# A change to a kernel

A Trainium2 kernel in Tile for eight cores. Each change is traced through the code before it is run; then its result is given, and at the end why.

## The inputs

From the reference program:

~~~python
D_MODEL = 2048
BATCH = 1
SEQ = 256
DEPTH = 1
A_HEADS = 16
A_HEAD_DIM = 128
A_PATTERNS = ((128, 1), (512, 4), (2048, 16))
A_BLOCK = 128
A_WIDTH = A_HEADS * A_HEAD_DIM
B_HEADS = 16
Q_LORA = 512
KV_LORA = 512
QK_NOPE = 128
QK_ROPE = 64
V_HEAD = 128
ROPE_THETA = 10000.0
Q_BLOCK = 128
N_KEYS = 128
N_EXPERTS = N_KEYS * N_KEYS
PEER_HEADS = 8
PEER_QDIM = 256
PEER_TOPK = 16
PEER_CHUNK = 128
LN_EPS = 1e-5
RMS_EPS = 1e-6
ALPHA = (2.0 * DEPTH) ** 0.25
BETA = (8.0 * DEPTH) ** -0.25
NEG = -1e30
IN_SIZES = (A_WIDTH, A_WIDTH, A_WIDTH, Q_LORA, KV_LORA, QK_ROPE, 2 * D_MODEL)
IN_WIDTH = sum(IN_SIZES)
IN_SPLITS = tuple(int(v) for v in np.cumsum(IN_SIZES)[:-1])
kernel_name = 'hybrid_dilated_mla_peer_deepnorm'
~~~

The reference program's inputs, by name, type and shape, before any split over the cores:

~~~text
x: bfloat16 [1, 256, 2048]
w_in: bfloat16 [1, 2048, 11328]
b_gates: bfloat16 [1, 4096]
a_w_out: bfloat16 [1, 2048, 2048]
mla_q_norm: bfloat16 [1, 512]
mla_w_uq: bfloat16 [1, 512, 3072]
mla_kv_norm: bfloat16 [1, 512]
mla_w_ukv: bfloat16 [1, 512, 4096]
mla_w_out: bfloat16 [1, 2048, 2048]
w_out: bfloat16 [1, 2048, 2048]
ln1_g: bfloat16 [1, 2048]
ln1_b: bfloat16 [1, 2048]
peer_w_query: bfloat16 [1, 2048, 2048]
peer_sub_keys_1: bfloat16 [1, 128, 128]
peer_sub_keys_2: bfloat16 [1, 128, 128]
peer_expert_down: bfloat16 [1, 16384, 2048]
peer_expert_up: bfloat16 [1, 16384, 2048]
ln2_g: bfloat16 [1, 2048]
ln2_b: bfloat16 [1, 2048]
~~~

## The kernel

This version passes the check below.

~~~python
import math
import ml_dtypes
import numpy as np
import concourse.bass as bass
import concourse.tile as tile
from concourse import mybir
F32 = mybir.dt.float32
BF = mybir.dt.bfloat16
F16 = mybir.dt.float16
U16 = mybir.dt.uint16
ALU = mybir.AluOpType
AF = mybir.ActivationFunctionType
AX = mybir.AxisListType
GROUPS = [list(range(8))]
ALPHA = 2.0 ** 0.25
KB = 1024
_CORES = ("core_a", "core_b", "hbm")
def input_shard_spec():
    return {
        "a_w_out": (None, None, _CORES),
        "mla_w_uq": (None, None, _CORES),
        "mla_w_ukv": (None, None, _CORES),
        "mla_w_out": (None, None, _CORES),
        "w_out": (None, _CORES, None),
        "peer_w_query": (None, None, _CORES),
        "peer_expert_down": (None, _CORES, None),
        "peer_expert_up": (None, _CORES, None),
    }
def _alibi_tables():
    out = np.zeros((8, 128, 2, 2, 384), dtype=ml_dtypes.bfloat16)
    i = np.arange(256)[:, None]
    j = np.arange(256)[None, :]
    d = i - j
    cnt = ((d >= 0) & (d <= 128)).astype(np.float64)
    cnt += (d >= 0) & (d % 4 == 0)
    cnt += (d >= 0) & (d % 16 == 0)
    for head in range(16):
        slope = 2.0 ** (-8.0 * (head + 1) / 16)
        val = np.where(cnt > 0, -slope * d + np.log(np.maximum(cnt, 0.5)), -1e30)
        hi = val.astype(ml_dtypes.bfloat16)
        lo = np.where(cnt > 0, val - hi.astype(np.float64), 0.0).astype(ml_dtypes.bfloat16)
        for part, m in enumerate((hi, lo)):
            out[head // 2, :, part, head % 2, 0:128] = m[0:128, 0:128]
            out[head // 2, :, part, head % 2, 128:384] = m[128:256, :]
    return out.reshape(8, 128, 1536)
def _rope_table():
    half = 32
    inv = (np.float32(10000.0) ** (-np.arange(half, dtype=np.float32) / half)).astype(np.float32)
    ang = np.arange(256, dtype=np.float32)[:, None] * inv[None, :]
    c = np.cos(ang).T.astype(np.float32)
    s = np.sin(ang).T.astype(np.float32)
    swap = np.zeros((64, 64), np.float32)
    for m in range(64):
        swap[(m + 32) % 64, m] = 1.0
    return np.concatenate(
        [np.concatenate([c, c], 0), np.concatenate([-s, s], 0), swap], 1
    )
def kernel(tc: tile.TileContext, ins: dict, outs: list) -> None:
    nc = tc.nc
    v, sc, te, gp, sy = nc.vector, nc.scalar, nc.tensor, nc.gpsimd, nc.sync
    pid = sy.partition_id()
    pidv = v.partition_id()
    with (
        tc.sbuf_pool(name="arena", bufs=1) as ar,
        tc.sbuf_pool(name="small", bufs=1) as sm,
        tc.sbuf_pool(name="work", bufs=2) as wk,
        tc.psum_pool(name="pmm", bufs=4) as pmm,
        tc.psum_pool(name="plg", bufs=2) as plg,
        tc.psum_pool(name="ptp", bufs=2) as ptp,
    ):
        def at(off, shape, dt, name):
            return ar.tile(shape, dt, name=name, offset=int(off))
        bump = {"p": 36 * KB}
        slots = {}
        def early(shape, dt, name):
            size = int(np.prod(shape[1:])) * mybir.dt.size(dt)
            size = -(-size // 32) * 32
            t = at(bump["p"], shape, dt, name)
            bump["p"] += size
            assert bump["p"] <= 64 * KB, name
            return t
        def early2(shape, dt, name):
            n, offs = slots.setdefault(name, [0, []])
            if n < 2:
                offs.append(bump["p"])
                t = early(shape, dt, f"{name}{n}")
            else:
                t = at(offs[n % 2], shape, dt, f"{name}{n}")
            slots[name][0] += 1
            return t
        def rsqrt(y, x, tmp):
            I32 = mybir.dt.int32
            v.tensor_scalar(tmp.bitcast(I32), x.bitcast(I32), 1, None, op0=ALU.logical_shift_right)
            v.tensor_scalar(y.bitcast(I32), tmp.bitcast(I32), -1.0, 1597463007.0, op0=ALU.mult, op1=ALU.add)
            for _ in range(3):
                v.scalar_tensor_tensor(tmp, y, -0.5, y, op0=ALU.mult, op1=ALU.mult)
                v.tensor_tensor(tmp, tmp, x, op=ALU.mult)
                v.scalar_tensor_tensor(y, tmp, 1.5, y, op0=ALU.add, op1=ALU.mult)
        def mm(name="mm"):
            return pmm.tile([128, 512], F32, name="mm")
        def lg():
            return plg.tile([128, 512], F32, name="lg")
        def xchg(out, in_, **word):
            with tc.collective(replica_groups=GROUPS, shared_outs=[out], sems=1) as cc:
                (s,) = cc.sems
                cc.remote_dma_broadcast_einops(out, in_, remote_sem=s, **word)
                cc.wait_inc(s, 16, acquire=[out])
        class Group:
            def __init__(self, outs):
                self.block = tc.collective(replica_groups=GROUPS, shared_outs=[t[:] for t in outs], sems=len(outs))
                self.cc = self.block.__enter__()
                self.sems = list(self.cc.sems)
            def send(self, out, in_, **word):
                s = self.sems.pop(0)
                self.cc.remote_dma_broadcast_einops(out, in_, remote_sem=s, **word)
                self.cc.wait_inc(s, 16, acquire=[out])
            def close(self):
                self.block.__exit__(None, None, None)
        def load_rows(t, src):
            src = src.rearrange("(k p) c -> p k c", p=128)
            return [lambda k=k: sy.dma_start(out=t[:, k : k + 2], in_=src[:, k : k + 2]) for k in range(0, 16, 2)]
        stack = tc.manual_schedule(
            engines={mybir.EngineType.PE, mybir.EngineType.DVE, mybir.EngineType.Activation, mybir.EngineType.SP}
        )
        stack.__enter__()
        identf = sm.tile([128, 128], F32, name="identf")
        gp.memset(identf[:], 0.0)
        gp.affine_select(
            out=identf[:], in_=identf[:], compare_op=ALU.not_equal, fill=1.0, base=0,
            pattern=[[-1, 128]], channel_multiplier=1,
        )
        identb = sm.tile([128, 128], BF, name="identb")
        identh = sm.tile([128, 128], F16, name="identh")
        onesf = sm.tile([128, 128], F32, name="onesf")
        gp.memset(onesf[:], 1.0 / 2048)
        onesb = sm.tile([128, 2], BF, name="onesb")
        gp.memset(onesb[:], 1.0)
        cmask = sm.tile([128, 128], BF, name="cmask")
        gp.memset(cmask[:], 0.0)
        gp.affine_select(
            out=cmask[:], in_=cmask[:], compare_op=ALU.is_ge, fill=-1e30, base=0,
            pattern=[[-1, 128]], channel_multiplier=1,
        )
        iota16 = sm.tile([128, 16], F16, name="iota16")
        gp.iota(iota16[:], pattern=[[1, 16]], base=0, channel_multiplier=0, allow_small_or_imprecise_dtypes=True)
        xn = at(0, [128, 8, 512], BF, "xn")
        xs = ins["x"][0].rearrange("(c j) (a d) -> a j c d", j=32, a=4)
        for a in range(4):
            (sy if a % 2 == 0 else sc).dma_start(out=xn[32 * a : 32 * a + 32], in_=xs[a])
        w_in = ins["w_in"][0]
        def load_win(t, col, eng=sy):
            src = w_in[:, col].rearrange("(a b j q) c -> a q j b c", a=4, b=8, q=2)
            for a in range(4):
                for q in range(2):
                    eng.dma_start(out=t[32 * a : 32 * a + 32, :, q, :], in_=src[a, q])
        wc = at(96 * KB, [128, 8, 2, 128], BF, "wc")
        load_win(wc[:], bass.ds(pid * 128 + 6144, 128))
        wkr = at(100 * KB, [128, 8, 2, 64], BF, "wkr")
        wqk = [at((102 + 8 * m) * KB, [128, 8, 2, 256], BF, f"wqk{m}") for m in range(2)]
        wv = at(118 * KB, [128, 8, 2, 256], BF, "wv")
        wg = [at((126 + 8 * m) * KB, [128, 8, 2, 256], BF, f"wg{m}") for m in range(2)]
        vrow = sm.tile([4, 128], BF, name="vrow")
        nrow = sm.tile([8, 128], BF, name="nrow")
        gp.dma_start(out=nrow[0:4, :], in_=ins["mla_q_norm"][0].rearrange("(k p) -> k p", k=4))
        gp.dma_start(out=nrow[4:8, :], in_=ins["mla_kv_norm"][0].rearrange("(k p) -> k p", k=4))
        load_win(wkr[:], slice(7168, 7232), gp)
        load_win(wqk[0][:], bass.ds(pid * 256, 256))
        lrow = sm.tile([32, 256], BF, name="lrow")
        for n, nm in enumerate(("ln1_g", "ln1_b", "ln2_g", "ln2_b")):
            sy.dma_start(
                out=lrow[8 * n : 8 * n + 8, :].rearrange("b (a i) -> b a i", a=4),
                in_=ins[nm][0].rearrange("(a b i) -> b a i", a=4, b=8),
            )
        for hf in range(2):
            sy.dma_start(
                out=vrow[2 * hf : 2 + 2 * hf, :],
                in_=ins["b_gates"][0][bass.ds(pid * 256 + 2048 * hf, 256)].rearrange("(m p) -> m p", m=2),
            )
        load_win(wqk[1][:], bass.ds(pid * 256 + 2048, 256))
        load_win(wv[:], bass.ds(pid * 256 + 4096, 256))
        ed = ins["peer_expert_down"][0].rearrange("(e c j) (a d) -> e a j c d", c=4, j=32, a=4)
        EdT, nats = {}, {}
        def load_ed(et):
            nat = at((152, 156, 184, 188, 152, 156, 184, 188, 96, 118, 122, 152, 156, 184, 188, 96)[et] * KB, [128, 4, 512], BF, f"nat{et}")
            for a in range(4):
                sy.dma_start(out=nat[32 * a : 32 * a + 32], in_=ed[et, a])
            nats[et] = nat
        abias = at(149 * KB, [128, 1536], BF, "abias")
        ab_d = nc.inline_tensor(_alibi_tables(), name="c_alibi")
        sy.dma_start(out=abias[:], in_=ab_d[:][bass.ds(pid, 1)].rearrange("o p f -> (o p) f"))
        uq = at(142 * KB, [128, 4, 384], BF, "uq")
        sy.dma_start(out=uq[:], in_=ins["mla_w_uq"][0].rearrange("(k p) c -> p k c", p=128))
        rope_d = nc.inline_tensor(_rope_table(), name="c_rope")
        rope = early([64, 576], F32, "rope")
        sy.dma_start(out=rope[:], in_=rope_d[:])
        ropec, ropes, swp = rope[:, 0:256], rope[:, 256:512], rope[:, 512:576]
        krows = sm.tile([128, 2, 128], BF, name="krows")
        for m in range(2):
            sy.dma_start(out=krows[:, m, :], in_=ins[f"peer_sub_keys_{m + 1}"][0])
        load_ed(0)
        ukv = at(145 * KB, [128, 4, 512], BF, "ukv")
        sy.dma_start(out=ukv[:], in_=ins["mla_w_ukv"][0].rearrange("(k p) c -> p k c", p=128))
        load_win(wg[0][:], bass.ds(pid * 256 + 7232, 256))
        load_ed(1)
        load_win(wg[1][:], bass.ds(pid * 256 + 7232 + 2048, 256))
        awo = at(64 * KB, [128, 16, 256], BF, "awo")
        mwo = at(72 * KB, [128, 16, 256], BF, "mwo")
        wout = at(80 * KB, [128, 2, 2048], BF, "wout")
        wq = at(88 * KB, [128, 8, 2, 256], BF, "wq")
        wq_s = ins["peer_w_query"][0].rearrange("(a b j q) c -> a j b (q c)", a=4, b=8, q=2)
        first = load_rows(awo, ins["a_w_out"][0]) + load_rows(mwo, ins["mla_w_out"][0])
        after = {
            3: [
                lambda k=k, q=q: sy.dma_start(
                    out=wout[:, k, q : q + 512], in_=ins["w_out"][0][128 * k : 128 * k + 128, q : q + 512]
                )
                for q in range(0, 2048, 512)
                for k in range(2)
            ],
            5: [
                lambda a=a, b=b: sy.dma_start(
                    out=wq[32 * a : 32 * a + 32, b : b + 4].rearrange("p b q c -> p b (q c)"), in_=wq_s[a][:, b : b + 4]
                )
                for a in range(4)
                for b in range(0, 8, 4)
            ],
        }
        for f in first:
            f()
        load_ed(2)
        for f in after[3]:
            f()
        load_ed(3)
        chunks = {"n": 0, "limit": 9}
        def blocks(out, lo, src):
            v.transpose(
                out[:].rearrange("p b t q -> p b (t q)").bitcast(F32)[:, :, lo : lo + 32],
                src.bitcast(F32).rearrange("p (b j) -> p b j", j=32),
            )
        def tr_to(n):
            tr(max(0, n - chunks["n"]))
        def tr(n):
            for _ in range(n):
                et, c = divmod(chunks["n"], 4)
                if et >= chunks["limit"]:
                    return
                if c == 0:
                    EdT[et] = at(4 * et * KB, [128, 8, 128, 2], BF, f"EdT{et}")
                blocks(EdT[et], 32 * c, nats[et][:, c, :])
                chunks["n"] += 1
                if c == 3 and et < 4:
                    load_ed(et + 4)
                    for f in after.get(et + 4, ()):
                        f()
                    if et == 3:
                        for n in range(8, 11):
                            load_ed(n)
                elif c == 3 and et < 9:
                    load_ed(et + 7)
        xT = at(160 * KB, [128, 8, 256, 2], BF, "xT")
        for c in range(8):
            blocks(xT, 32 * c, xn[:, c, :])
        v.tensor_copy(identb[:], identf[:])
        vecs = sm.tile([128, 76], F32, name="vecs")
        pst = ptp.tile([128, 1024], BF, name="tp")
        te.transpose(pst[:, 0:8], nrow[:], identb[0:8, 0:8])
        v.tensor_copy(vecs[:, 68:76], pst[:, 0:8])
        gown = sm.tile([128, 1], F32, name="gown")
        v.tensor_copy(gown[:], vecs[:, bass.ds(pidv + 68, 1)])
        bgh = sm.tile([128, 4], F32, name="bgh")
        TILES = [(b, q) for b in range(8) for q in range(2)]
        def proj(out, w, lo, width):
            for n, (b, q) in enumerate(TILES):
                te.matmul(out, w[:, b, q, lo : lo + width], xT[:, b, :, q], start=n == 0, stop=n == 15)
        csend = early([128, 130], F32, "csend")
        ps = mm()
        proj(ps[:, 0:256], wc, 0, 128)
        sc.activation(csend[:, 0:128].bitcast(F16), ps[:, 0:256], AF.Identity, scale=gown[:, 0:1])
        sqc = early([128, 256], BF, "sqc")
        sc.activation(sqc[:], ps[:, 0:256], AF.Square)
        qT = early([128, 2, 256], F16, "qT")
        kT = early([128, 2, 256], F16, "kT")
        vA = early([128, 2, 256], F16, "vA")
        crecv = early([128, 8, 130], F32, "crecv")
        for hh in range(2):
            ps = mm()
            proj(ps[:, 0:256], wqk[0], 128 * hh, 128)
            sc.activation(qT[:, hh, :], ps[:, 0:256], AF.Copy, scale=128.0 ** -0.5)
            if hh == 1:
                ps = lg()
                for t in range(2):
                    te.matmul(
                        ps[:, t : t + 1], sqc[:, 128 * t : 128 * t + 128], onesb[:, 0:1], start=True, stop=True
                    )
                v.tensor_copy(csend[:, 128:130], ps[:, 0:2])
                xchg(crecv[:], csend[:], repeat="R p f -> S p R f")
                v.tensor_copy(identh[:], identf[:])
                sel16f = sm.tile([128, 16], F32, name="sel16f")
                v.tensor_reduce(
                    sel16f[:], identf[:].rearrange("p (r t) -> p t r", t=16), axis=AX.X, op=ALU.add
                )
                sel16 = sm.tile([128, 16], F16, name="sel16")
                v.tensor_copy(sel16[:], sel16f[:])
                tpv = ptp.tile([128, 1024], BF, name="tp")
                te.transpose(tpv[:, 64:68], vrow[:], identb[0:4, 0:4])
                for q in range(2):
                    te.transpose(tpv[:, 32 * q : 32 * q + 32], lrow[:, q::2], identb[0:32, 0:32])
                v.tensor_scalar(bgh[:], tpv[:, 64:68], 0.5, None, op0=ALU.mult)
                v.tensor_copy(
                    vecs[:, 0:64].rearrange("p (n b q) -> p q n b", n=4, q=2),
                    tpv[:, 0:64].rearrange("p (q n b) -> p q n b", q=2, n=4),
                )
                xown = sm.tile([128, 16, 32], F32, name="xown")
                for it in range(2):
                    for q in range(2):
                        v.tensor_scalar(
                            xown[:].rearrange("p (b q) (i t) -> p q i b t", q=2, i=2)[:, q, it],
                            xT[:, :, bass.ds(pidv * 16 + 128 * it, 16), q], ALPHA, None, op0=ALU.mult,
                        )
        for hh in range(2):
            ps = mm()
            proj(ps[:, 0:256], wqk[1], 128 * hh, 128)
            sc.copy(kT[:, hh, :], ps[:, 0:256])
        for t in range(2):
            ps = mm()
            for n, (b, q) in enumerate(TILES):
                te.matmul(
                    ps[:, 0:256], xT[:, b, 128 * t : 128 * t + 128, q], wv[:, b, q, :], start=n == 0, stop=n == 15
                )
            sc.copy(vA[:, t, :], ps[:, 0:256])
        crec = [crecv[:, r, 0:128].bitcast(F16) for r in range(8)]
        ab = abias[:].rearrange("p (s h c) -> p s h c", s=2, h=2)
        asend = [sm.tile([128, 2, 128], F16, name=f"asend{it}") for it in range(2)]
        bsend = [sm.tile([128, 2, 128], F16, name=f"bsend{it}") for it in range(2)]
        qn = early([128, 2, 256], F16, "qn")
        kn = early([128, 2, 256], F16, "kn")
        qr = early([64, 2, 256], F16, "qr")
        krr = early([64, 256], F16, "krr")
        vB = early([128, 2, 256], F16, "vB")
        rms = early([128, 2, 2], F32, "rms")
        rsc = early([128, 2], F32, "rsc")
        units = [(br, hh, it) for it in range(2) for br in "AB" for hh in range(2)]
        state = {}
        def step1(u):
            br, hh, it = units[u]
            L = 128 * (it + 1)
            tk = slice(128 * it, 128 * it + 128)
            ps = lg()
            m = wk.tile([128, 4], F32, name="sm_m")
            if br == "A":
                lo = 0 if it == 0 else 128
                te.matmul(ps[:, 0:L], qT[:, hh, tk], kT[:, hh, 0:L], start=True, stop=False)
                te.matmul(ps[:, 0:L], identb[:], ab[:, 0, hh, lo : lo + L], start=False, stop=False)
                te.matmul(ps[:, 0:L], identb[:], ab[:, 1, hh, lo : lo + L], start=False, stop=True)
                scale = 1.0
            else:
                te.matmul(ps[:, 0:L], qn[:, hh, tk], kn[:, hh, 0:L], start=True, stop=False)
                te.matmul(ps[:, 0:L], qr[:, hh, tk], krr[:, 0:L], start=False, stop=False)
                te.matmul(ps[:, L - 128 : L], identb[:], cmask[:], start=False, stop=True)
                scale = rsc[:, it : it + 1]
            v.reduce_max(m[:, 0:1], ps[:, 0:L], axis=AX.X)
            v.tensor_scalar(m[:, 1:2], m[:, 0:1], scale, -1.0, op0=ALU.mult, op1=ALU.mult)
            e = early2([128, 256], F32, "sm_e")
            sc.activation(e[:, 0:L], ps[:, 0:L], AF.Exp, bias=m[:, 1:2], scale=scale, accum_out=m[:, 2:3])
            state[u] = [m, e]
        def step2(u):
            br, hh, it = units[u]
            L = 128 * (it + 1)
            m, e = state[u]
            v.reciprocal(m[:, 3:4], m[:, 2:3])
            p = early2([128, 256], F16, "sm_p")
            v.tensor_scalar(p[:, 0:L], e[:, 0:L], m[:, 3:4], None, op0=ALU.mult)
            state[u] = p
        def step3(u):
            br, hh, it = units[u]
            L = 128 * (it + 1)
            p = state[u]
            tp = ptp.tile([128, 1024], F16, name="tp")
            for jt in range(it + 1):
                te.transpose(tp[:, 128 * jt : 128 * jt + 128], p[:, 128 * jt : 128 * jt + 128], identh[:])
            pt = early2([128, 256], F16, "sm_pt")
            sc.copy(pt[:, 0:L], tp[:, 0:L])
            state[u] = pt
        def step4(u):
            br, hh, it = units[u]
            pt = state[u]
            vt = vA if br == "A" else vB
            out = (asend if br == "A" else bsend)[it][:, hh, :]
            ps = mm()
            for jt in range(it + 1):
                te.matmul(
                    ps[:, 0:128], vt[:, jt, 128 * hh : 128 * hh + 128], pt[:, 128 * jt : 128 * jt + 128],
                    start=jt == 0, stop=jt == it,
                )
            v.tensor_copy(out, ps[:, 0:128])
        krf = early([64, 256], F32, "krf")
        qrf = early([64, 512], F32, "qrf")
        rt1 = early([64, 512], F32, "rt1")
        rkb = early([128, 256], F32, "rkb")
        def rope_apply(out, src, w, tmp):
            n = w // 256
            ps = mm()
            te.matmul(ps[0:64, 0:w], swp, src, start=True, stop=True)
            def rest():
                v.tensor_tensor(
                    tmp.rearrange("p (n t) -> p n t", n=n), ps[0:64, 0:w].rearrange("p (n t) -> p n t", n=n),
                    ropes.unsqueeze(1).to_broadcast([64, n, 256]), op=ALU.mult,
                )
                gp.tensor_tensor(
                    src.rearrange("p (n t) -> p n t", n=n), src.rearrange("p (n t) -> p n t", n=n),
                    ropec.unsqueeze(1).to_broadcast([64, n, 256]), op=ALU.mult,
                )
                v.tensor_tensor(out, src, tmp, op=ALU.add)
            later.append(rest)
        def f_kr():
            ps = mm()
            proj(ps[0:64, 0:256], wkr, 0, 64)
            sc.copy(krf[:], ps[0:64, 0:256])
        diag = early([128, 256], F32, "diag")
        def f_rms():
            ss = early([128, 2, 2], F32, "ss")
            v.tensor_reduce(
                ss[:], crecv[:, :, 128:130].rearrange("p (g r) t -> p g t r", g=2), axis=AX.X, op=ALU.add,
            )
            rmt = early([128, 2, 2], F32, "rmt")
            v.tensor_scalar(ss[:], ss[:], 1.0 / 512, 1e-6, op0=ALU.mult, op1=ALU.add)
            flat = lambda t: t[:].rearrange("p a b -> p (a b)")
            rsqrt(flat(rms), flat(ss), flat(rmt))
            v.tensor_scalar(rsc[:], rms[:, 0, :], 192.0 ** -0.5, None, op0=ALU.mult)
            for t in range(2):
                v.tensor_scalar(
                    diag[:, 128 * t : 128 * t + 128], identf[:], rms[:, 1, t : t + 1], 2048.0,
                    op0=ALU.mult, op1=ALU.mult,
                )
        def f_qr():
            ps = mm()
            for hh in range(2):
                for k in range(4):
                    te.matmul(
                        ps[0:64, 256 * hh : 256 * hh + 256], uq[:, k, 192 * hh + 128 : 192 * hh + 192],
                        crec[k], start=k == 0, stop=k == 3,
                    )
            sc.copy(qrf[:], ps[0:64, :])
        def f_rkb():
            ps = mm()
            te.matmul(ps[:, 0:256], onesf[:], diag[:], start=True, stop=True)
            sc.copy(rkb[:], ps[:, 0:256])
        def f_qn(hh):
            ps = mm()
            for k in range(4):
                te.matmul(ps[:, 0:256], uq[:, k, 192 * hh : 192 * hh + 128], crec[k], start=k == 0, stop=k == 3)
            sc.copy(qn[:, hh, :], ps[:, 0:256])
        def f_kn(hh):
            ps = mm()
            for k in range(4):
                te.matmul(ps[:, 0:256], ukv[:, k, 256 * hh : 256 * hh + 128], crec[4 + k], start=k == 0, stop=k == 3)
            later.append(lambda: v.tensor_tensor(kn[:, hh, :], ps[:, 0:256], rkb[:], op=ALU.mult))
        ukv_v = ukv[:].rearrange("p k (h c) -> p k h c", h=2)
        def f_v(t):
            ps = mm()
            for k in range(4):
                te.matmul(
                    ps[:, 0:256].rearrange("p (h c) -> p h c", h=2), crec[4 + k][:, 128 * t : 128 * t + 128],
                    ukv_v[:, k, :, 128:256], start=k == 0, stop=k == 3,
                )
            sc.activation(vB[:, t, :], ps[:, 0:256], AF.Copy, scale=rms[:, 1, t : t + 1])
        gates = sm.tile([128, 4, 256], F16, name="gates")
        later, now = [], []
        def f_gate(n):
            hf, m = divmod(n, 2)
            ps = mm()
            proj(ps[:, 0:256], wg[hf], 128 * m, 128)
            th = early2([128, 256], F32, "th")
            sc.activation(th[:], ps[:, 0:256], AF.Tanh, bias=bgh[:, n : n + 1], scale=0.5)
            later.append(lambda: v.tensor_scalar(gates[:, n, :], th[:], 0.5, 0.5, op0=ALU.mult, op1=ALU.add))
        def f_rope():
            rope_apply(qr[:].rearrange("p h t -> p (h t)"), qrf[:], 512, rt1[:])
            rope_apply(krr[:], krf[:], 256, rt1[:, 0:256])
        gv = gates[:].rearrange("p (h m) t -> p h m t", h=2)
        tA, yb = {}, {}
        def small(off, shape, dt, name):
            return at(off * KB, shape, dt, name)
        def f_ya(it):
            ps = mm()
            for m in range(2):
                for k in range(16):
                    te.matmul(
                        ps[:, 128 * m : 128 * m + 128], awo[:, k, 128 * m : 128 * m + 128],
                        arecv[it][:, k // 2, k % 2, :], start=k == 0, stop=k == 15,
                    )
            tA[it] = small(128 + it, [128, 2, 128], F32, f"tA{it}")
            v.tensor_tensor(
                tA[it][:], ps[:, 0:256].rearrange("p (m t) -> p m t", m=2), gv[:, 0, :, 128 * it : 128 * it + 128],
                op=ALU.mult,
            )
        def f_yb(it, ms):
            if it not in yb:
                yb[it] = mm()
            for m in ms:
                for k in range(16):
                    te.matmul(
                        yb[it][:, 128 * m : 128 * m + 128], mwo[:, k, 128 * m : 128 * m + 128],
                        brecv[it][:, k // 2, k % 2, :], start=k == 0, stop=k == 15,
                    )
        def f_t(it):
            tk = slice(128 * it, 128 * it + 128)
            tB = small(130 + it, [128, 2, 128], F32, f"tB{it}")
            v.tensor_tensor(tB[:], yb[it][:, 0:256].rearrange("p (m t) -> p m t", m=2), gv[:, 1, :, tk], op=ALU.mult)
            tT = small(132 + 0.5 * it, [128, 2, 128], F16, f"tT{it}")
            v.tensor_tensor(tT[:], tA[it][:], tB[:], op=ALU.add)
            yb[it] = tT
        def f_mix(it):
            tT = yb[it]
            ms = small(144 + 4 * it, [128, 8, 2, 4, 32], F16, f"ms{it}")
            for a in range(4):
                ps = mm()
                for k in range(2):
                    te.matmul(ps[:], tT[:, k, :], wout[:, k, 512 * a : 512 * a + 512], start=k == 0, stop=k == 1)
                src = ps[:].rearrange("p (b j q) -> p b q j", j=32, q=2)
                if it == 1 or a % 2 == 0:
                    sc.copy(ms[:, :, :, a, :], src)
                else:
                    v.tensor_copy(ms[:, :, :, a, :], src)
            group.send(mr[it][:], ms[:].rearrange("p b q a j -> p (b q a j)"), rearrange="R (S t) f -> S (R t) f")
        def flush():
            for f in later:
                f()
            later.clear()
        KT = sm.tile([128, 2, 128], BF, name="KT")
        def f_keys():
            tp = ptp.tile([128, 1024], BF, name="tp")
            for m in range(2):
                te.transpose(tp[:, 128 * m : 128 * m + 128], krows[:, m, :], identb[:])
            v.tensor_copy(KT[:].rearrange("p m k -> p (m k)"), tp[:, 0:256])
        fill = [
            [f_kr, f_qr, f_rkb, lambda: f_qn(0), lambda: f_qn(1), lambda: f_kn(0), lambda: f_kn(1)],
            [flush, f_rope, flush, lambda: f_v(0), lambda: f_gate(0)], [lambda: f_v(1), f_keys],
            [lambda: f_gate(1)], [lambda: f_gate(2)], [lambda: f_gate(3)], [lambda: f_ya(0)],
            [lambda: f_yb(0, (0, 1)), lambda: f_t(0)], [lambda: f_mix(0)], [],
        ]
        arecv = [at((168 + 4 * it) * KB, [128, 8, 2, 128], F16, f"arecv{it}") for it in range(2)]
        brecv = [at((176 + 4 * it) * KB, [128, 8, 2, 128], F16, f"brecv{it}") for it in range(2)]
        mr = [at((102 + 4 * it) * KB, [128, 2048], F16, f"mr{it}") for it in range(2)]
        hT = [at((110 + 4 * it) * KB, [128, 8, 16, 16], F16, f"hT{it}") for it in range(2)]
        rrecv = [sm.tile([128, 48], F16, name=f"rrecv{it}") for it in range(2)]
        group = Group([*arecv, *brecv, *mr, *hT, rrecv[0]])
        def send_y(recv, mine):
            group.send(
                recv[:].rearrange("p r h t -> p r (h t)"), mine[:].rearrange("p h t -> p (h t)"),
                repeat="R p f -> S p R f",
            )
        sends = {3: (arecv[0], asend[0]), 5: (brecv[0], bsend[0]), 7: (arecv[1], asend[1]), 9: (brecv[1], bsend[1])}
        f_rms()
        for u in range(10):
            if 1 <= u <= 8:
                step2(u - 1)
            if u < 8:
                step1(u)
            if u != 1:
                now, later[:] = list(later), []
            if u in (3, 5, 7, 8, 9):
                step4(u - 2)
            if u in sends:
                send_y(*sends[u])
            for f in fill[u]:
                f()
            tr((0, 0, 1, 2, 2, 1, 1, 1, 0, 0)[u])
            for f in now:
                f()
            if u in (2, 4, 6):
                step4(u - 2)
            if 1 <= u <= 8:
                step3(u - 1)
            tr((0, 0, 1, 2, 2, 1, 1, 1, 0, 0)[u])
        warm = sm.tile([128, 1], F32, name="warm")
        sc.activation(warm[:], onesf[:, 0:1], AF.Sqrt)
        f_ya(1)
        iot = at(140 * KB, [128, 128, 16], F16, "iot")
        gp.iota(iot[:], pattern=[[1, 128], [0, 16]], base=0, channel_multiplier=0, allow_small_or_imprecise_dtypes=True)
        chunks["limit"] = 16
        tr_to(18)
        def norm_sums(r, r2off, svoff, name):
            r2 = small(r2off, [128, 16, 16], F32, f"r2_{name}")
            sv = small(svoff, [128, 32], F32, f"sv_{name}")
            sc.activation(r2[:], r[:], AF.Square)
            v.tensor_reduce(sv[:, 0:16], r[:].rearrange("p b t -> p t b"), axis=AX.X, op=ALU.add)
            v.tensor_reduce(sv[:, 16:32], r2[:].rearrange("p b t -> p t b"), axis=AX.X, op=ALU.add)
            return r2, sv
        def norm_apply(r, r2, svs, mvoff, n, name, last):
            mv = small(mvoff, [128, 4, 16], F32, f"mv_{name}")
            ps = lg()
            for k, sv in enumerate(svs):
                te.matmul(ps[:, 0:32], onesf[:], sv, start=k == 0, stop=k == len(svs) - 1)
            v.tensor_copy(mv[:, 0, :], ps[:, 0:16])
            v.tensor_tensor(mv[:, 2, :], mv[:, 0, :], mv[:, 0, :], op=ALU.mult)
            v.scalar_tensor_tensor(mv[:, 2, :], ps[:, 16:32], 1e-5, mv[:, 2, :], op0=ALU.add, op1=ALU.subtract)
            sc.activation(mv[:, 3, :], mv[:, 2, :], AF.Sqrt)
            g = vecs[:, 32 * n : 32 * n + 16].unsqueeze(2).to_broadcast([128, 16, 16])
            bvec = vecs[:, 32 * n + 16 : 32 * n + 32].unsqueeze(2).to_broadcast([128, 16, 16])
            v.tensor_tensor(r[:], r[:], mv[:, 0:1, :].to_broadcast([128, 16, 16]), op=ALU.subtract)
            v.tensor_tensor(r2[:], r[:], g, op=ALU.mult)
            v.reciprocal(mv[:, 3, :], mv[:, 3, :])
            v.tensor_tensor(r2[:], r2[:], mv[:, 3:4, :].to_broadcast([128, 16, 16]), op=ALU.mult)
            last(r2, bvec)
        h32 = sm.tile([128, 2, 16, 16], F32, name="h32")
        xown_v = xown[:].rearrange("p b (i t) -> p b i t", i=2)
        ln1 = {}
        def ln1_gather(it):
            ps = lg()
            for b in range(16):
                te.matmul(
                    ps[:, 16 * b : 16 * b + 16], mr[it][:, 128 * b : 128 * b + 128], sel16[:], start=True, stop=True
                )
            rowt = small(133 + it, [128, 16, 16], F32, f"rowt{it}")
            v.tensor_tensor(
                rowt[:], ps[:, 0:256].rearrange("p (b t) -> p b t", b=16), xown_v[:, :, it, :], op=ALU.add,
            )
            ln1[it] = (rowt, *norm_sums(rowt, 135 + it, 137 + it, f"a{it}"))
        def ln1_apply(it):
            rowt, r2, sv = ln1[it]
            hs = small(139 + 0.5 * it, [128, 16, 16], F16, f"hs{it}")
            def ln1_last(tmp, bvec):
                v.tensor_tensor(hs[:], tmp[:], bvec, op=ALU.add)
            norm_apply(rowt, r2, [sv[:]], 137.25 + it, 0, f"a{it}", ln1_last)
            group.send(
                hT[it][:].rearrange("p r b t -> p r (b t)"), hs[:].rearrange("p b t -> p (b t)"),
                repeat="R p f -> S p R f",
            )
        def keep_h(it):
            v.tensor_tensor(
                h32[:, it], ln1[it][1][:], vecs[:, 16:32].unsqueeze(2).to_broadcast([128, 16, 16]), op=ALU.add
            )
        ln1_gather(0)
        tr_to(20)
        ln1_apply(0)
        f_yb(1, (0, 1))
        f_t(1)
        f_mix(1)
        tr_to(36)
        def query(it):
            base = 128 + 6 * it
            qs = small(base, [128, 2, 128], F16, f"qs{it}")
            ps = mm()
            for m in range(2):
                for n, (b, q) in enumerate(TILES):
                    te.matmul(
                        ps[:, 128 * m : 128 * m + 128].rearrange("p (r t) -> p r t", r=8),
                        wq[:, b, q, 128 * m : 128 * m + 128], hT[it][:, :, n, :], start=n == 0, stop=n == 15,
                    )
            sc.copy(qs[:].rearrange("p m t -> p (m t)"), ps[:, 0:256])
            return qs
        def scores(it, qs):
            base = 128 + 6 * it
            ps = lg()
            for m in range(2):
                te.matmul(ps[:, 128 * m : 128 * m + 128], qs[:, m, :], KT[:, m, :], start=True, stop=True)
            S0 = small(base + 1, [128, 2, 128], F32, f"S0{it}")
            sc.copy(S0[:].rearrange("p n k -> p (n k)"), ps[:, 0:256])
            S1 = small(base + 2, [128, 2, 128], F32, f"S1{it}")
            top = sm.tile([128, 2, 16], F32, name=f"top{it}")
            tix = sm.tile([128, 2, 16], U16, name=f"tix{it}")
            for n in range(2):
                v.max(top[:, n, 0:8], S0[:, n, :])
                v.max_index(tix[:, n, 0:8], top[:, n, 0:8], S0[:, n, :])
                v.match_replace(out=S1[:, n, :], in_to_replace=top[:, n, 0:8], in_values=S0[:, n, :], imm_value=-3.0e38)
                v.max(top[:, n, 8:16], S1[:, n, :])
                v.max_index(tix[:, n, 8:16], top[:, n, 8:16], S1[:, n, :])
            tixf = sm.tile([128, 2, 16], F16, name=f"tixf{it}")
            v.tensor_copy(tixf[:], tix[:])
            C0 = small(base + 3, [128, 16, 16], F32, f"C0{it}")
            v.tensor_tensor(
                C0[:], top[:, 0, :].unsqueeze(2).to_broadcast([128, 16, 16]),
                top[:, 1, :].unsqueeze(1).to_broadcast([128, 16, 16]), op=ALU.add,
            )
            C1 = small(base + 4, [128, 256], F32, f"C1{it}")
            ts = sm.tile([128, 16], F32, name=f"ts{it}")
            pos = sm.tile([128, 16], U16, name=f"pos{it}")
            cf = C0[:].rearrange("p a b -> p (a b)")
            v.max(ts[:, 0:8], cf)
            v.max_index(pos[:, 0:8], ts[:, 0:8], cf)
            v.match_replace(out=C1[:], in_to_replace=ts[:, 0:8], in_values=cf, imm_value=-3.0e38)
            v.max(ts[:, 8:16], C1[:])
            v.max_index(pos[:, 8:16], ts[:, 8:16], C1[:])
            return tixf, ts, pos
        def decode(it, tixf, ts, pos):
            base = 128 + 6 * it
            rinfo = sm.tile([128, 3, 16], F16, name=f"rinfo{it}")
            gz = sm.tile([128, 4], F32, name=f"gz{it}")
            ge = sm.tile([128, 16], F32, name=f"ge{it}")
            v.tensor_scalar(gz[:, 0:1], ts[:, 0:1], -1.0, None, op0=ALU.mult)
            sc.activation(ge[:], ts[:], AF.Exp, bias=gz[:, 0:1], accum_out=gz[:, 1:2])
            pu = sm.tile([128, 2, 16], U16, name=f"pu{it}")
            pf = sm.tile([128, 2, 16], F16, name=f"pf{it}")
            v.tensor_scalar(pu[:, 0], pos[:], 4, None, op0=ALU.logical_shift_right)
            v.tensor_scalar(pu[:, 1], pos[:], 15, None, op0=ALU.bitwise_and)
            v.tensor_copy(pf[:], pu[:])
            eq = small(base + 5, [128, 2, 16, 16], F16, f"eq{it}")
            v.tensor_tensor(
                eq[:], pf[:].unsqueeze(3).to_broadcast([128, 2, 16, 16]),
                iota16[:].unsqueeze(1).unsqueeze(1).to_broadcast([128, 2, 16, 16]), op=ALU.is_equal,
            )
            v.tensor_tensor(eq[:], eq[:], tixf[:].unsqueeze(2).to_broadcast([128, 2, 16, 16]), op=ALU.mult)
            with nc.allow_low_precision("one-hot pick of an integer below 128"):
                v.tensor_reduce(rinfo[:, 0:2, :], eq[:], axis=AX.X, op=ALU.add)
            v.reciprocal(gz[:, 2:3], gz[:, 1:2])
            v.tensor_scalar(rinfo[:, 2, :], ge[:], gz[:, 2:3], None, op0=ALU.mult)
            return rinfo
        def route(it, rinfo):
            rsend = sm.tile([16, 8, 48], F16, name=f"rsend{it}")
            tp = ptp.tile([128, 1024], F16, name="tp")
            for q in range(3):
                te.transpose(tp[0:16, 128 * q : 128 * q + 128], rinfo[:, q, :], identh[:])
            v.tensor_copy(
                rsend[:].rearrange("k s (q t) -> k s q t", q=3),
                tp[0:16, 0:384].rearrange("k (q s t) -> k s q t", q=3, s=8),
            )
            (xchg if it else group.send)(rrecv[it][:], rsend[:], rearrange="R p S f -> S (R p) f")
            if it == 0:
                group.close()
            return rrecv[it]
        def onehots(it, rrecv):
            oh2 = small(144, [128, 128, 16], F16, f"oh2{it}")
            oh1 = small(148, [128, 128, 16], F16, f"oh1{it}")
            def rb(q):
                return rrecv[:, 16 * q : 16 * q + 16].unsqueeze(1).to_broadcast([128, 128, 16])
            v.tensor_tensor(oh2[:], rb(1), iot[:], op=ALU.is_equal)
            v.tensor_tensor(oh1[:], rb(0), iot[:], op=ALU.is_equal)
            v.tensor_tensor(oh1[:], oh1[:], rb(2), op=ALU.mult)
            return oh2, oh1
        def gate_matrix(it, oh2, oh1):
            gs = small(176 + 4 * it, [128, 8, 16, 16], F16, f"gs{it}")
            for tg in range(4):
                ps = mm()
                for u in range(4):
                    t = 4 * tg + u
                    te.matmul(ps[:, 128 * u : 128 * u + 128], oh2[:, :, t], oh1[:, :, t], start=True, stop=True)
                src = ps[:].rearrange("p (u s i) -> p s i u", u=4, s=8)
                dst = gs[:, :, :, 4 * tg : 4 * tg + 4]
                if tg % 2 == 0:
                    sc.copy(dst, src)
                else:
                    v.tensor_copy(dst, src)
            G = Gs[it]
            send_G[it](
                G[:].rearrange("p r i t -> p r (i t)"), gs[:].rearrange("p s i t -> p s (i t)"),
                rearrange="R p S f -> S p R f",
            )
            return G
        Gs = [small(184 + 4 * it, [128, 8, 16, 16], F16, f"G{it}") for it in range(2)]
        AT = [small(160 + 4 * it, [128, 16, 8, 16], F16, f"AT{it}") for it in range(2)]
        Eu = {}
        ETS = [*range(8, 14), 14, 15, 1, 2, 0, 3, 4, 5, 6, 7]
        def load_up(lo, hi):
            for et in ETS[lo:hi]:
                off = (96, 100, 104, 118, 122, 152, 156, 0)[et] if et < 8 else 64 + 4 * (et - 8)
                Eu[et] = at(off * KB, [128, 2048], BF, f"Eu{et}")
                for q in range(0, 2048, 512):
                    sy.dma_start(
                        out=Eu[et][:, q : q + 512],
                        in_=ins["peer_expert_up"][0][128 * et : 128 * et + 128, q : q + 512],
                    )
        def down(it, g, after={}):
            ps = mm()
            for et in range(4 * g, 4 * g + 4):
                o = ps[:, 128 * (et % 4) : 128 * (et % 4) + 128].rearrange("p (r t) -> p r t", r=8)
                for n, (b, q) in enumerate(TILES):
                    te.matmul(o, EdT[et][:, b, :, q], hT[it][:, :, n, :], start=n == 0, stop=n == 15)
                after.get(et - 4 * g, lambda: None)()
            sc.activation(AT[it][:, 4 * g : 4 * g + 4].rearrange("p e r t -> p (e r t)"), ps[:], AF.Gelu)
        def weigh(it, G):
            Gv = G[:].rearrange("p r i t -> p i r t")
            for q in range(4):
                d = AT[it][:, 4 * q : 4 * q + 4]
                v.tensor_tensor(d, d, Gv[:, 4 * q : 4 * q + 4], op=ALU.mult)
        def up(it, c, ys, n0):
            ps = mm()
            for et in ETS:
                te.matmul(
                    ps[:].rearrange("p (a f) -> p a f", a=4), AT[it][:, et].rearrange("p r t -> p (r t)"),
                    Eu[et][:].rearrange("p (a c f) -> p c a f", a=4, c=4)[:, c], start=et == ETS[0], stop=et == ETS[-1],
                )
            dst = ys[:, n0 : n0 + 4].rearrange("p (b q) a j -> p q a b j", q=2)
            src = ps[:].rearrange("p (a b j q) -> p q a b j", a=4, b=2, q=2)
            sc.copy(dst[:, 0], src[:, 0])
            v.tensor_copy(dst[:, 1], src[:, 1])
        def send(it, c, n, ys):
            yr = yrs[it, c]
            last.send(yr[:], ys[:].rearrange("p n a j -> p (n a j)"), rearrange="R (S t) f -> S (R t) f")
            return yr
        def gather(it, c, n, yr, rfin, r2, sv):
            ps = lg()
            w = 4 * n
            for b in range(w):
                te.matmul(
                    ps[:, 16 * b : 16 * b + 16], yr[:, 128 * b : 128 * b + 128], sel16[:], start=True, stop=True,
                )
            r = rfin[:, 4 * c : 4 * c + w, :]
            v.scalar_tensor_tensor(
                r, h32[:, it, 4 * c : 4 * c + w, :], ALPHA, ps[:, 0 : 16 * w].rearrange("p (b t) -> p b t", b=w),
                op0=ALU.mult, op1=ALU.add,
            )
            q = r2[:, 4 * c : 4 * c + w, :]
            sc.activation(q, r, AF.Square)
            v.tensor_reduce(sv[:, c, 0:16], r.rearrange("p b t -> p t b"), axis=AX.X, op=ALU.add)
            v.tensor_reduce(sv[:, c, 16:32], q.rearrange("p b t -> p t b"), axis=AX.X, op=ALU.add)
        out_v = outs[0][0].rearrange("(i r t) (a f) -> i a t r f", i=2, r=8, a=8)
        def ln2(it, rfin, r2, svs):
            base = 128 + 4 * it
            oT = small(base + 3, [128, 4, 2, 16, 2], BF, f"oT{it}")
            def last(tmp, bvec):
                for q in range(2):
                    v.tensor_tensor(
                        oT[:].rearrange("p c s t q -> p q s c t")[:, q],
                        tmp[:].rearrange("p (s c q) t -> p q s c t", s=2, q=2)[:, q],
                        bvec.rearrange("p (s c q) t -> p q s c t", s=2, q=2)[:, q], op=ALU.add,
                    )
            norm_apply(rfin, r2, svs, base + 2.5, 1, f"b{it}", last)
            oN = small(base + 3.5, [128, 256], BF, f"oN{it}")
            v.transpose(oN[:].bitcast(F32), oT[:].rearrange("p c s t q -> p (c s t q)").bitcast(F32))
            return oN
        def finish(it, oN):
            orc = orcs[it]
            last.send(orc[:], oN[:], repeat="R p f -> S p R f")
            for a in range(8):
                (sy if it == 0 else (sy, sc, sy, sc, sy, sc, gp, gp)[a]).dma_start(out=out_v[it, a], in_=orc[16 * a : 16 * a + 16])
        send_G = {0: xchg}
        load_up(0, 1)
        qs0 = query(0)
        got = {}
        def second():
            ln1_gather(1)
            tr(2)
        down(0, 0, {0: lambda: got.update(a=scores(0, qs0)), 3: second})
        down(0, 1, {1: lambda: ln1_apply(1)})
        tr(64)
        load_up(1, 6)
        down(0, 2)
        qs1 = query(1)
        load_up(6, 16)
        got.update(i=decode(0, *got["a"]))
        for it in range(2):
            keep_h(it)
        down(0, 3)
        def routed():
            got.update(r=route(0, got["i"]))
            got.update(a=scores(1, qs1))
        down(1, 0, {0: routed})
        oh = onehots(0, got["r"])
        ri1 = decode(1, *got["a"])
        down(1, 1)
        down(1, 2, {0: lambda: got.update(g=gate_matrix(0, *oh)), 3: lambda: got.update(r=route(1, ri1))})
        G0 = got["g"]
        weigh(0, G0)
        oh = onehots(1, got["r"])
        down(1, 3)
        yrs = {
            (i, c): small(off, [128, 512 * n], F16, f"yr{i}{c}")
            for i, c, n, off in ((0, 0, 4, 4), (1, 0, 2, 8), (1, 2, 1, 10), (1, 3, 1, 11))
        }
        orcs = [small(12 + 4 * it, [128, 8, 256], BF, f"orc{it}") for it in range(2)]
        last = Group([Gs[1], yrs[0, 0], yrs[1, 0], yrs[1, 2], orcs[0], yrs[1, 3], orcs[1]])
        send_G[1] = last.send
        sc.activation(warm[:], onesf[:, 0:1], AF.Sqrt)
        ys = small(168, [128, 16, 4, 32], F16, "ys0")
        for c in range(4):
            up(0, c, ys, 4 * c)
            if c == 1:
                G1 = gate_matrix(1, *oh)
            if c == 2:
                weigh(1, G1)
        yr = send(0, 0, 4, ys)
        rf = [small(128 + 4 * it, [128, 16, 16], F32, f"rfin{it}") for it in range(2)]
        r2 = [small(129 + 4 * it, [128, 16, 16], F32, f"r2_b{it}") for it in range(2)]
        sv = [small(130 + 4 * it, [128, 4, 32], F32, f"sv_b{it}") for it in range(2)]
        ysa = small(172, [128, 8, 4, 32], F16, "ys1a")
        up(1, 0, ysa, 0)
        gather(0, 0, 4, yr, rf[0], r2[0], sv[0])
        up(1, 1, ysa, 4)
        yra = send(1, 0, 2, ysa)
        oN = ln2(0, rf[0], r2[0], [sv[0][:, 0]])
        ysb = small(174, [128, 4, 4, 32], F16, "ys1b")
        up(1, 2, ysb, 0)
        yrb = send(1, 2, 1, ysb)
        finish(0, oN)
        gather(1, 0, 2, yra, rf[1], r2[1], sv[1])
        ysc = small(175, [128, 4, 4, 32], F16, "ys1c")
        up(1, 3, ysc, 0)
        yrc = send(1, 3, 1, ysc)
        gather(1, 2, 1, yrb, rf[1], r2[1], sv[1])
        gather(1, 3, 1, yrc, rf[1], r2[1], sv[1])
        oN = ln2(1, rf[1], r2[1], [sv[1][:, c] for c in (0, 2, 3)])
        finish(1, oN)
        last.close()
        stack.__exit__(None, None, None)
~~~

## The check

Each version is built for the chip and then run in the instruction-level simulator with its race detector on. The run must end, and the outputs must be finite and agree with the reference within bounds. A version can fail by a data race, a semaphore race, a deadlock, NaN or inf, wrong values, a read of memory that it has not written, or a refusal by the build. The simulator fills memory that was never written with NaN and refuses most reads of bytes that still belong to an earlier tile. Tile gives a tile its slot at its first write; tiles of one tag take their slots in the order in which the code first writes them, while other ready work may be reordered; a deadlock over slots is found when the kernel is built.

## Change 1, to the kernel above

~~~diff
--- before.py
+++ after.py
@@ -257,6 +257,12 @@
                             load_ed(n)
                 elif c == 3 and et < 9:
                     load_ed(et + 7)
+        heat = onesf[:].bitcast(BF)
+        def spin(n):
+            ps = lg()
+            for _ in range(n):
+                te.matmul(ps[:, 0:256], heat[:, 0:128], heat, start=True, stop=True)
+        spin(34)
         xT = at(160 * KB, [128, 8, 256, 2], BF, "xT")
         for c in range(8):
             blocks(xT, 32 * c, xn[:, c, :])
@@ -564,21 +570,21 @@
                 send_y(*sends[u])
             for f in fill[u]:
                 f()
-            tr((0, 0, 1, 2, 2, 1, 1, 1, 0, 0)[u])
+            tr((0, 0, 1, 2, 2, 1, 1, 1, 1, 1)[u])
             for f in now:
                 f()
             if u in (2, 4, 6):
                 step4(u - 2)
             if 1 <= u <= 8:
                 step3(u - 1)
-            tr((0, 0, 1, 2, 2, 1, 1, 1, 0, 0)[u])
+            tr((0, 0, 1, 2, 2, 1, 1, 1, 1, 1)[u])
         warm = sm.tile([128, 1], F32, name="warm")
         sc.activation(warm[:], onesf[:, 0:1], AF.Sqrt)
         f_ya(1)
         iot = at(140 * KB, [128, 128, 16], F16, "iot")
         gp.iota(iot[:], pattern=[[1, 128], [0, 16]], base=0, channel_multiplier=0, allow_small_or_imprecise_dtypes=True)
         chunks["limit"] = 16
-        tr_to(18)
+        tr_to(22)
         def norm_sums(r, r2off, svoff, name):
             r2 = small(r2off, [128, 16, 16], F32, f"r2_{name}")
             sv = small(svoff, [128, 32], F32, f"sv_{name}")
@@ -615,7 +621,7 @@
             v.tensor_tensor(
                 rowt[:], ps[:, 0:256].rearrange("p (b t) -> p b t", b=16), xown_v[:, :, it, :], op=ALU.add,
             )
-            ln1[it] = (rowt, *norm_sums(rowt, 135 + it, 137 + it, f"a{it}"))
+            ln1[it] = (rowt, *norm_sums(rowt, 126 + it, 137 + it, f"a{it}"))
         def ln1_apply(it):
             rowt, r2, sv = ln1[it]
             hs = small(139 + 0.5 * it, [128, 16, 16], F16, f"hs{it}")
@@ -630,13 +636,15 @@
             v.tensor_tensor(
                 h32[:, it], ln1[it][1][:], vecs[:, 16:32].unsqueeze(2).to_broadcast([128, 16, 16]), op=ALU.add
             )
+        spin(13)
         ln1_gather(0)
-        tr_to(20)
+        spin(13)
+        tr_to(24)
         ln1_apply(0)
         f_yb(1, (0, 1))
         f_t(1)
         f_mix(1)
-        tr_to(36)
+        tr_to(42)
         def query(it):
             base = 128 + 6 * it
             qs = small(base, [128, 2, 128], F16, f"qs{it}")
@@ -661,9 +669,13 @@
             tix = sm.tile([128, 2, 16], U16, name=f"tix{it}")
             for n in range(2):
                 v.max(top[:, n, 0:8], S0[:, n, :])
+            for n in range(2):
+                v.match_replace(out=S1[:, n, :], in_to_replace=top[:, n, 0:8], in_values=S0[:, n, :], imm_value=-3.0e38)
+            for n in range(2):
                 v.max_index(tix[:, n, 0:8], top[:, n, 0:8], S0[:, n, :])
-                v.match_replace(out=S1[:, n, :], in_to_replace=top[:, n, 0:8], in_values=S0[:, n, :], imm_value=-3.0e38)
+            for n in range(2):
                 v.max(top[:, n, 8:16], S1[:, n, :])
+            for n in range(2):
                 v.max_index(tix[:, n, 8:16], top[:, n, 8:16], S1[:, n, :])
             tixf = sm.tile([128, 2, 16], F16, name=f"tixf{it}")
             v.tensor_copy(tixf[:], tix[:])
@@ -710,7 +722,7 @@
             tp = ptp.tile([128, 1024], F16, name="tp")
             for q in range(3):
                 te.transpose(tp[0:16, 128 * q : 128 * q + 128], rinfo[:, q, :], identh[:])
-            v.tensor_copy(
+            sc.copy(
                 rsend[:].rearrange("k s (q t) -> k s q t", q=3),
                 tp[0:16, 0:384].rearrange("k (q s t) -> k s q t", q=3, s=8),
             )
@@ -831,16 +843,14 @@
             ln1_gather(1)
             tr(2)
         down(0, 0, {0: lambda: got.update(a=scores(0, qs0)), 3: second})
-        down(0, 1, {1: lambda: ln1_apply(1)})
+        down(0, 1, {3: lambda: ln1_apply(1)})
         tr(64)
         load_up(1, 6)
         down(0, 2)
+        got.update(i=decode(0, *got["a"]))
+        down(0, 3)
         qs1 = query(1)
         load_up(6, 16)
-        got.update(i=decode(0, *got["a"]))
-        for it in range(2):
-            keep_h(it)
-        down(0, 3)
         def routed():
             got.update(r=route(0, got["i"]))
             got.update(a=scores(1, qs1))
@@ -848,9 +858,11 @@
         oh = onehots(0, got["r"])
         ri1 = decode(1, *got["a"])
         down(1, 1)
-        down(1, 2, {0: lambda: got.update(g=gate_matrix(0, *oh)), 3: lambda: got.update(r=route(1, ri1))})
+        down(1, 2, {1: lambda: got.update(g=gate_matrix(0, *oh)), 3: lambda: got.update(r=route(1, ri1))})
         G0 = got["g"]
         weigh(0, G0)
+        for it in range(2):
+            keep_h(it)
         oh = onehots(1, got["r"])
         down(1, 3)
         yrs = {
~~~

### Trace

1. The hunks, in the diff's order.
   - (a) `heat`, `spin` and `spin(34)`: `onesf` read as bf16, one tile of tag `lg` per call.
   - (b) Loop `tr` counts for u = 8, 9 go from 0 to 1 twice each, and `tr_to(18)` becomes 22: `EdT`, `nat` and the SP loads.
   - (c) `norm_sums` scratch `r2` moves from 135+it to 126+it KB.
   - (d) Two `spin(13)` around `ln1_gather(0)`; `tr_to` goes 20→24 and 36→42.
   - (e) `scores`: the DVE top-16 operations are regrouped over n.
   - (f) `route`: `v.tensor_copy` becomes `sc.copy` into `rsend`.
   - (g) `ln1_apply(1)` moves from callback 1 to 3; `decode(0)` and `down(0, 3)` now precede `query(1)`; `load_up(6, 16)` follows `query(1)`.
   - (h) `gate_matrix(0)` moves from callback 0 to 1; `keep_h` moves after `weigh(0, G0)`.

2. Hunk (a). Are the operands written and legal? `gp.memset(onesf[:], 1.0 / 2048)` stands before `spin(34)`. `onesf` is [128,128] fp32, so the bitcast view is [128,256] bf16. The value 2^-11 is 0x3A000000, whose halves 0x0000 and 0x3A00 are finite bf16 numbers. The stationary operand has 128 columns, the moving one 256, and the output is 256 fp32 = 1 KiB, inside one 2 KiB bank as the Trainium skill's PSUM page requires. Each matmul has `start=True, stop=True`, so nothing accumulates. Taking both operands from one tensor only reads SBUF, through two ports. `ps` is never read, so no wrong value can leave it. Closed by the memset line.

3. Can `spin` starve tag `lg`, with `bufs=2`? The first user after `spin(34)` is the sum of squares, read by `v.tensor_copy(csend[:, 128:130], ps[:, 0:2])`. A spin tile has only PE accessors, so it frees once its matmuls finish. Around `ln1_gather(0)` the tiles run spin, gather, spin, `norm_apply`. If slots alternate as a, b, a, b, the last waits for the DVE read of the gather tile, `v.tensor_tensor(rowt[:], ps[:, 0:256]...)`. That read precedes `tr_to(24)` and `ln1_apply(0)` on DVE and needs only the gather matmuls, already issued on PE. No cycle. Live tiles occupy different banks, so no bank conflict arises.

4. Hunk (b), counts. Cumulative chunks at the ends of u = 2..7 are 2, 6, 10, 12, 14, 16; then u=8 gives 18 and u=9 gives 20. The limit of 9 expert tiles is 36 chunks, so no early return. Chunk 16 opens `EdT4` at 16 KB, from `nat4` at 152 KB, loaded when chunk 3 finished. Chunk 19 calls `load_ed(11)`, also at 152 KB, right after the last read of `nat4`. `tr_to(22)` does chunks 20 and 21 from `nat5`; `tr_to(24)` finishes it and loads `nat12` at 156 KB. Each load follows the readers of the tile it replaces, and no DVE transpose precedes its load in program order.

5. `tr_to(42)` goes further: et 6, 7, 8, 9 in full and two chunks of et 10. Chunks 27, 31 and 35 issue `nat13`, `nat14`, `nat15` at 184, 188 and 96 KB, over finished `nat6`, `nat7`, `nat8`. `nat9` and `nat10` (118, 122 KB, over `wv`) were issued when chunk 15 finished, in u=7; `wv` was last read by the `vA` projections.

6. `EdT9` lies at 36–40 KB and `EdT10` at 40–44 KB, where the `early` tiles start. Is any early tile still needed after `f_mix(1)`? The rope table, `csend`, `sqc`, q/k/v and `crecv` are read inside the unit loop or before it. `crecv` begins at 36 KB + 2304 + 544 + 512 + 3·1024 = 36 KB + 6432 bytes, so `EdT10` overlaps it; its last readers are the `f_v` calls at u=1 and 2. The last early operands, `pt` and `vB`, are read by `step4(7)` at u=9. `f_gate(3)` at u=5 puts its closure on `later`, and u=6 runs it through `now`. After the loop only `sm` tiles and offsets of 64 KB and above are used. The new writes wait only on earlier instructions. Closed.

7. `second` then runs `tr(2)`, chunks 42 and 43, finishing `EdT10`; `tr(64)` ends at the limit of 16 tiles. `down(0, 2)` reads `EdT8..11` only after `tr(64)`. Earlier, `down(0, 0)` and `down(0, 1)` need et 0..7, which 42 chunks cover.

8. Hunk (c). `r2` is 16·16·4 = 1024 bytes, at 126–127 and 127–128 KB. The earlier owner is `wg[0]`, 126–134 KB, last read by `f_gate(1)` at u=3. Later neighbours are `nat10`/`Eu4` at 122–126 and `tA0`/`qs0`/`rfin0` from 128 KB. No offset falls between, so nothing overwrites `r2` once written.

9. That matters for hunk (h). `keep_h(it)` reads `ln1[it][1]`, the new `r2`, after `scores(1, qs1)` has written `S01` at 135 KB and `S11` at 136 KB. At the old offsets the late read would find those bytes taken; at 126/127 it does not. What does `r2` hold? `norm_apply` leaves (r − mean)·g·rstd there, and `ln1_last` writes `hs`, not `r2`. `h32` is first read in `gather(0, ...)`, later on DVE. Closed by `norm_sums(rowt, 126 + it, 137 + it, ...)`.

10. Hunk (e). For each n, `top[:, n, 0:8]` is written before both the `match_replace` and the `max_index` that read it; `S1[:, n]` is written before the second `v.max`, and `S0` is unchanged throughout. Every `max_index` names its own values, so regrouping leaves no match list shared. The DVE page warns that same-engine read-after-write needs a semaphore; Tile places those. Same results.

11. Hunk (f). ScalarE reads fp16 from PSUM at any element-aligned address and writes fp16 to SBUF, which the PSUM page's table allows. Shapes on both sides are [16, 8, 3, 16]. The transposes precede the copy on PE; the copy precedes the Gelu of the same `down` on ACT. That Gelu needs only later PE matmuls, which do not wait for `rsend`. No cycle.

12. Hunk (g), group order. Sends remain `arecv0`, `brecv0`, `arecv1`, `mr0`, `brecv1`, `hT0`, `mr1`, `hT1`, `rrecv0`: nine, for nine semaphores popped in order, alike on all cores. `ln1_apply(1)` still precedes `query(1)`, the first reader of `hT[1]`. At callback 3 its Sqrt stands before the Gelu of `down(0, 1)`, which needs only matmuls already issued.

13. Offsets in the new order: `decode(0)` writes `eq0` at 133 KB over `rowt0`, dead since `ln1_apply(0)`. `query(1)` writes `qs1` at 134 KB over `rowt1`, dead since `ln1_apply(1)`. `load_up(6, 16)` brings `Eu14` and `Eu15` to 88 and 92 KB over `wq`, whose last reader `query(1)` stands just before it. `Eu7` at 0 KB overlaps `EdT0`, still read by `down(1, 0)`. It is last in `ETS`, and PE needs no `Eu` until `up(0, 0)`, so the SP wait does not close a loop.

14. Hunk (h), the rest. `gate_matrix(0)` at callback 1 still precedes `route(1)` at 3, so the two `xchg` blocks keep their order, and the first group closed in `route(0)`. Its four `mm` tiles turn over through ACT and DVE copies while `down` holds one of four slots; each copy needs only matmuls already issued.

15. Forecast: no fault follows from any hunk. The riskiest new access is the late `keep_h` read of `r2`, closed by the move to 126/127 KB; next is `EdT9`/`EdT10` over the early tiles, closed by `step4(7)` at u=9. A small doubt remains over how the builder treats never-read PSUM tiles.

Verdict before the run: it passes the check (chance of passing: 90 in 100).

### Result

The version passed the check.

## Why change 1 passed

A near version deadlocked:

~~~text
concourse.bass_interp.DeadlockException: Deadlock detected!
Tile r2_a0_1101 (needed by I-1103, InstActivation from kernel.py::591) is waiting for a slot of tag 'offset=145408 bytes=1024 bufs=1 align_bytes=32' of pool 'arena' (bufs=1); live tiles on the bytes of that tag's free slots: iot_1062.
Tile nat12_1122 (needed by I-1123, InstDMACopy from kernel.py::186) is waiting for a slot of tag 'offset=159744 bytes=4096 bufs=1 align_bytes=32' of pool 'arena' (bufs=1); all of that tag's slots are held by nat5_763.
If the tiles on a line above must be live at the same time, raise bufs= for their tag or give some of them another tag.
[cut]
~~~

From that version to this one:

~~~diff
--- before.py
+++ after.py
@@ -622,5 +622,5 @@
                 rowt[:], ps[:, 0:256].rearrange("p (b t) -> p b t", b=16), xown_v[:, :, it, :], op=ALU.add,
             )
-            ln1[it] = (rowt, *norm_sums(rowt, 142 + it, 137 + it, f"a{it}"))
+            ln1[it] = (rowt, *norm_sums(rowt, 126 + it, 137 + it, f"a{it}"))
         def ln1_apply(it):
             rowt, r2, sv = ln1[it]
~~~

The place most likely to break was the scratch `r2`, which must now live from `norm_sums` until the late `keep_h`. `norm_sums(rowt, 126 + it, 137 + it, ...)` keeps it safe. Its 1024 bytes sit at 126 or 127 KB, where `wg[0]` was last read by `f_gate(1)` at u=3. Later tiles stop at 126 KB (`nat10`, `Eu4`) or begin at 128 KB.

The near version used `142 + it`. Offset 145408 is 142 KB, inside `iot`, which holds 140–144 KB. `iot` was already written by `gp.iota` and is read last by `onehots(1, ...)`. That call needs routing built from `hT`, which `ln1_apply` makes from `r2`. The message names exactly this pair: `r2_a0_1101` waits for a slot held by `iot_1062`.

The `nat12` line follows from it. `nat5` is released only by the DVE chunks of `tr_to(24)`, queued behind the DVE sum that needs `r2`.

The rule, shown by the message: a tile at a fixed offset gets its bytes only once the live tiles there are released. In the kernel before the change, `r2` stood at 135+it, clear of `iot`, and `keep_h` came before `scores(1, qs1)`. The near version gave no program, so nothing reached a chip.

The trace in hindsight. Steps 8 and 9 decided it, naming the offset that separates the two versions, though `iot` was not weighed. Step 6 is false: "After the loop only `sm` tiles and offsets of 64 KB and above are used". The `EdT` tiles at 4·et KB are used, and `yr` and `orc` sit below 64 KB; what holds is that no `early` tile is read again. Step 9 is false: "the late read would find those bytes taken". Tile would hold `S01` back until `keep_h`, likely a deadlock at build (not run). Step 11 is false in "That Gelu needs only later PE matmuls": a callback runs after its own tile's matmuls, so the Gelu also needs earlier ones, and for `route(1)` at callback 3 all of them are earlier; none waits for `rsend`, so there is still no cycle. The recounted chunks, the 6432 bytes and the nine sends agree. The pass settles step 15's doubt over never-read PSUM tiles, for the checker.

To carry over. When a read of a fixed-offset scratch tile is moved later, or its offset changes, list every other tile placed on those bytes. Check that none of those written earlier is released only by work depending on the scratch, and that the scratch's new last read does not wait for work on one written later.
